# Gate/up product loop: fixed issue order on all five engines, deferred epilogues moved to the caller, and modulation weight loads issued one step earlier

A Trainium2 kernel in Tile, reviewed for correctness before it was run.

## The reference

~~~python
import math
import jax, jax.numpy as jnp
from jax import lax
import numpy as np
D_MODEL = 1024
BATCH = 1
SEQ = 1024
DEPTH = 2
HEAD_DIM = 64
GRID_W = 64
NA_HEADS = 4
SW_HEADS = 6
SW_KV_HEADS = 2
AX_HEADS = 6
AX_KV_HEADS = 2
MIX_WIDTH = (NA_HEADS + SW_HEADS + AX_HEADS) * HEAD_DIM
NA_WIN_ROWS = 8
NA_WIN_COLS = 16
SW_RADIUS = 128
BLOCK = 128
T5_BUCKETS = 32
T5_MAX_DIST = 128
ROPE_THETA = 10000.0
FFN_HIDDEN = ((8 * D_MODEL + 3 * 256 - 1) // (3 * 256)) * 256
IN_SPLITS = (NA_HEADS * HEAD_DIM, NA_HEADS * HEAD_DIM, NA_HEADS * HEAD_DIM,
             SW_HEADS * HEAD_DIM, SW_KV_HEADS * HEAD_DIM, SW_KV_HEADS * HEAD_DIM,
             AX_HEADS * HEAD_DIM, AX_KV_HEADS * HEAD_DIM, AX_KV_HEADS * HEAD_DIM)
IN_WIDTH = sum(IN_SPLITS)
GROUP_WIDTHS = (NA_HEADS * HEAD_DIM, SW_HEADS * HEAD_DIM, AX_HEADS * HEAD_DIM)
EPS = 1e-6
NEG_INF = -1e30
kernel_name = "hybrid_parallel_heads_encoder"
def rms_norm(x, g):
    xf = x.astype(jnp.float32)
    y = xf * lax.rsqrt(jnp.mean(xf * xf, axis=-1, keepdims=True) + EPS)
    return (y * g.astype(jnp.float32)).astype(x.dtype)
def split_cols(t, sizes):
    out = []
    start = 0
    for s in sizes:
        out.append(t[..., start:start + s])
        start += s
    return out
def neighborhood_attention(q, k, v, rpb):
    B, S, H, d = q.shape
    rows = S // GRID_W
    kh = min(NA_WIN_ROWS, rows)
    kw = NA_WIN_COLS
    qg = q.reshape(B, rows, GRID_W, H, d)
    kg = k.reshape(B, rows, GRID_W, H, d)
    vg = v.reshape(B, rows, GRID_W, H, d)
    cols = jnp.arange(GRID_W)
    col_start = jnp.clip(cols - kw // 2, 0, GRID_W - kw)
    col_idx = col_start[:, None] + jnp.arange(kw)[None, :]
    col_off = col_idx - cols[:, None] + (NA_WIN_COLS - 1)
    scale = d ** -0.5
    def one_row(r):
        rs = jnp.clip(r - kh // 2, 0, rows - kh)
        k_band = lax.dynamic_slice_in_dim(kg, rs, kh, axis=1)
        v_band = lax.dynamic_slice_in_dim(vg, rs, kh, axis=1)
        k_nb = k_band[:, :, col_idx]
        v_nb = v_band[:, :, col_idx]
        q_row = lax.dynamic_index_in_dim(qg, r, axis=1, keepdims=False)
        s = jnp.einsum('bqhd,brqwhd->bhqrw', q_row, k_nb).astype(jnp.float32) * scale
        row_off = rs + jnp.arange(kh) - r + (NA_WIN_ROWS - 1)
        bias = rpb[:, row_off[None, :, None], col_off[:, None, :]]
        s = s + bias[None].astype(jnp.float32)
        p = jax.nn.softmax(s.reshape(B, H, GRID_W, kh * kw), axis=-1)
        p = p.reshape(B, H, GRID_W, kh, kw).astype(v.dtype)
        return jnp.einsum('bhqrw,brqwhd->bqhd', p, v_nb)
    out = lax.map(one_row, jnp.arange(rows))
    return out.transpose(1, 0, 2, 3, 4).reshape(B, S, H * d)
def t5_bucket(rel):
    nb = T5_BUCKETS // 2
    ret = (rel > 0).astype(jnp.int32) * nb
    n = jnp.abs(rel)
    max_exact = nb // 2
    nf = jnp.maximum(n, max_exact).astype(jnp.float32)
    large = max_exact + (jnp.log(nf / max_exact) / math.log(T5_MAX_DIST / max_exact)
                         * (nb - max_exact)).astype(jnp.int32)
    large = jnp.minimum(large, nb - 1)
    return ret + jnp.where(n < max_exact, n, large)
def sliding_window_attention(q, k, v, sink, t5_table):
    B, S, H, d = q.shape
    G = k.shape[2]
    R = H // G
    nb = S // BLOCK
    scale = d ** -0.5
    qb = q.reshape(B, nb, BLOCK, G, R, d)
    def band(t):
        tb = t.reshape(B, nb, BLOCK, G, d)
        pad = jnp.zeros_like(tb[:, :1])
        tp = jnp.concatenate([pad, tb, pad], axis=1)
        return jnp.concatenate([tp[:, :-2], tp[:, 1:-1], tp[:, 2:]], axis=2)
    kb = band(k)
    vb = band(v)
    qpos = jnp.arange(BLOCK)
    kpos = jnp.arange(3 * BLOCK) - BLOCK
    rel = kpos[None, :] - qpos[:, None]
    bias = t5_table[t5_bucket(rel)].astype(jnp.float32)
    bias = jnp.transpose(bias, (2, 0, 1)).reshape(G, R, BLOCK, 3 * BLOCK)
    kabs = jnp.arange(nb)[:, None] * BLOCK + kpos[None, :]
    valid = (jnp.abs(rel) <= SW_RADIUS)[None] & ((kabs >= 0) & (kabs < S))[:, None, :]
    s = jnp.einsum('bnqgrd,bnkgd->bngrqk', qb, kb).astype(jnp.float32) * scale + bias
    s = jnp.where(valid[None, :, None, None], s, NEG_INF)
    sink_logits = jnp.broadcast_to(sink.reshape(G, R, 1, 1).astype(jnp.float32), s.shape[:-1] + (1,))
    p = jax.nn.softmax(jnp.concatenate([s, sink_logits], axis=-1), axis=-1)[..., :-1]
    o = jnp.einsum('bngrqk,bnkgd->bnqgrd', p.astype(v.dtype), vb)
    return o.reshape(B, S, H * d)
def axial_rope_tables(S):
    t = jnp.arange(S)
    row = (t // GRID_W).astype(jnp.float32)
    col = (t % GRID_W).astype(jnp.float32)
    axis_dim = HEAD_DIM // 2
    freqs = ROPE_THETA ** (-jnp.arange(0, axis_dim, 2, dtype=jnp.float32) / axis_dim)
    ang = jnp.stack([row[:, None] * freqs, col[:, None] * freqs], axis=1)
    return jnp.cos(ang), jnp.sin(ang)
def apply_axial_rope(x, cos, sin):
    B, S, H, d = x.shape
    xr = x.reshape(B, S, H, 2, 2, d // 4).astype(jnp.float32)
    x1 = xr[..., 0, :]
    x2 = xr[..., 1, :]
    c = cos[None, :, None]
    s = sin[None, :, None]
    out = jnp.stack([x1 * c - x2 * s, x2 * c + x1 * s], axis=-2)
    return out.reshape(B, S, H, d).astype(x.dtype)
def axial_attention(q, k, v, gq, gk):
    B, S, H, d = q.shape
    G = k.shape[2]
    R = H // G
    nb = S // BLOCK
    scale = d ** -0.5
    cos, sin = axial_rope_tables(S)
    q = apply_axial_rope(rms_norm(q, gq), cos, sin)
    k = apply_axial_rope(rms_norm(k, gk), cos, sin)
    qb = q.reshape(B, nb, BLOCK, G, R, d).transpose(1, 0, 2, 3, 4, 5)
    def one_block(qblk):
        s = jnp.einsum('bqgrd,bkgd->bgrqk', qblk, k).astype(jnp.float32) * scale
        p = jax.nn.softmax(s, axis=-1).astype(v.dtype)
        return jnp.einsum('bgrqk,bkgd->bqgrd', p, v)
    o = lax.map(one_block, qb)
    return o.transpose(1, 0, 2, 3, 4, 5).reshape(B, S, H * d)
def setup_inputs(seed: int = 0) -> dict:
    key = jax.random.key(seed)
    ks = jax.random.split(key, 18)
    D = D_MODEL
    L = DEPTH
    F = FFN_HIDDEN
    def nrm(k, shape, scale):
        return jax.random.normal(k, shape, jnp.float32) * scale
    return {
        "x": nrm(ks[0], (BATCH, SEQ, D), 1.0),
        "c": nrm(ks[1], (BATCH, D), 1.0),
        "w_mod": nrm(ks[2], (L, D, 6 * D), 0.5 * D ** -0.5),
        "b_mod": nrm(ks[3], (L, 6 * D), 0.01),
        "g_attn": 1.0 + nrm(ks[4], (L, D), 0.01),
        "w_in": nrm(ks[5], (L, D, IN_WIDTH), D ** -0.5),
        "rpb_na": nrm(ks[6], (L, NA_HEADS, 2 * NA_WIN_ROWS - 1, 2 * NA_WIN_COLS - 1), 0.1),
        "sink_sw": nrm(ks[7], (L, SW_HEADS), 0.5),
        "t5_table": nrm(ks[8], (T5_BUCKETS, SW_HEADS), 0.1),
        "gq_ax": 1.0 + nrm(ks[9], (L, HEAD_DIM), 0.01),
        "gk_ax": 1.0 + nrm(ks[10], (L, HEAD_DIM), 0.01),
        "g_group": 1.0 + nrm(ks[11], (L, MIX_WIDTH), 0.01),
        "w_o": nrm(ks[12], (L, MIX_WIDTH, D), MIX_WIDTH ** -0.5),
        "g_ffn": 1.0 + nrm(ks[13], (L, D), 0.01),
        "w_gu": nrm(ks[14], (L, D, 2 * F), D ** -0.5),
        "w_down": nrm(ks[15], (L, F, D), F ** -0.5),
        "g_final": 1.0 + nrm(ks[16], (D,), 0.01),
    }
def reference(x, c, w_mod, b_mod, g_attn, w_in, rpb_na, sink_sw, t5_table, gq_ax, gk_ax,
              g_group, w_o, g_ffn, w_gu, w_down, g_final):
    B, S, D = x.shape
    cond = jax.nn.silu(c)
    for l in range(DEPTH):
        mod = cond @ w_mod[l] + b_mod[l]
        sh_a, sc_a, gt_a, sh_f, sc_f, gt_f = [m[:, None, :] for m in split_cols(mod, (D,) * 6)]
        h = rms_norm(x, g_attn[l]) * (1 + sc_a) + sh_a
        proj = h @ w_in[l]
        qa, ka, va, qb, kb, vb, qc, kc, vc = split_cols(proj, IN_SPLITS)
        ya = neighborhood_attention(qa.reshape(B, S, NA_HEADS, HEAD_DIM),
                                    ka.reshape(B, S, NA_HEADS, HEAD_DIM),
                                    va.reshape(B, S, NA_HEADS, HEAD_DIM), rpb_na[l])
        yb = sliding_window_attention(qb.reshape(B, S, SW_HEADS, HEAD_DIM),
                                      kb.reshape(B, S, SW_KV_HEADS, HEAD_DIM),
                                      vb.reshape(B, S, SW_KV_HEADS, HEAD_DIM),
                                      sink_sw[l], t5_table)
        yc = axial_attention(qc.reshape(B, S, AX_HEADS, HEAD_DIM),
                             kc.reshape(B, S, AX_KV_HEADS, HEAD_DIM),
                             vc.reshape(B, S, AX_KV_HEADS, HEAD_DIM), gq_ax[l], gk_ax[l])
        ga, gb, gc = split_cols(g_group[l], GROUP_WIDTHS)
        y = jnp.concatenate([rms_norm(ya, ga), rms_norm(yb, gb), rms_norm(yc, gc)], axis=-1)
        x = x + gt_a * (y @ w_o[l])
        h = rms_norm(x, g_ffn[l]) * (1 + sc_f) + sh_f
        gate, up = split_cols(h @ w_gu[l], (FFN_HIDDEN, FFN_HIDDEN))
        x = x + gt_f * ((jax.nn.silu(gate) * up) @ w_down[l])
    return rms_norm(x, g_final)
_drawn_inputs = setup_inputs
def setup_inputs(seed=0):
    import zlib
    import numpy as np
    out = dict(_drawn_inputs(seed))
    spreads = {}
    factors = {'g_attn': 8.0,
     'rpb_na': 6.647,
     'sink_sw': 8.0,
     't5_table': 7.348,
     'gq_ax': 8.0,
     'gk_ax': 8.0,
     'g_group': 8.0,
     'g_ffn': 8.0,
     'g_final': 5.791}
    for name, (base, spread) in spreads.items():
        noise = np.random.default_rng([zlib.crc32(name.encode()), seed]).standard_normal(out[name].shape)
        drawn = base * np.exp(spread * noise) if base else spread * noise
        out[name] = __import__('jax').numpy.asarray(drawn.astype(out[name].dtype))
    for name, factor in factors.items():
        out[name] = (out[name] * factor).astype(out[name].dtype)
    return out
~~~

## The kernel before

This version passed the check below.

Parts that the change does not touch are left out, as marked.

~~~python
from contextlib import ExitStack
from itertools import chain
import numpy as np
import concourse.bass as bass
from concourse import mybir
from concourse._compat import with_exitstack
from concourse.masks import make_identity
F32 = mybir.dt.float32
F32R = mybir.dt.float32r
I32 = mybir.dt.int32
AF = mybir.ActivationFunctionType
ALU = mybir.AluOpType
AX = mybir.AxisListType
PSUM = bass.MemoryType.PSUM
DRAM = bass.MemoryType.DRAM
P = 128
D = 1024
S = 1024
KC = D // P
H = 512
FF = 2816
NF = FF // P
NB = NF // 2
EPS = 1e-6
MASKED = 1e30
BIG = 3.0e38
PS_T = 3
class Engine:
    def __init__(self, tc, engine):
        self.tc, self.engine = tc, engine
        self.pinned, self.last = False, None
    def __getattr__(self, name):
        op = getattr(self.engine, name)
        def issue(*args, **kwargs):
            ins = op(*args, **kwargs)
            if self.pinned:
                if self.last is not None:
                    self.tc.add_manual_dep(
# ... lines 39 to 59 left out
def trunk(ctx: ExitStack, tc, A, C, out):
# ... lines 61 to 63 left out
    )
    def pin(engines, on):
        for e in engines:
            e.pinned = on
    def open_pool(name, bufs=1, side="left", space=None):
# ... lines 69 to 73 left out
        cm = tc.tile_pool(**kw)
# ... lines 75 to 78 left out
    cp = ctx.enter_context(tc.tile_pool(name="const", bufs=1))
    wp = ctx.enter_context(tc.tile_pool(name="weights", bufs=1))
    dp = ctx.enter_context(tc.tile_pool(name="dram", bufs=1, space=DRAM))
    def pad(pl, size):
        pl.tile([P, size // 4], F32, name="pad", tag="pad")
# ... lines 84 to 86 left out
    identr = cp.tile([P, P], F32R, name="identr")
    id_cm, idp = open_pool("id")
    ident = idp.tile([P, P], F32, name="ident")
    make_identity(nc, ident)
    dve.tensor_copy(identr, ident)
    onesr = cp.tile([P, P], F32R, name="onesr")
# ... lines 93 to 96 left out
    epst = cp.tile([P, 1], F32, name="epst")
    dve.memset(epst, EPS)
    condT = cp.tile([P, KC], F32, name="condT")
    vecs = [cp.tile([P, 72], F32, name=f"vecs{l}") for l in range(2)]
    mods = [v[:, 0:48] for v in vecs]
    gsc = [v[:, 48:64] for v in vecs]
    sinkc = cp.tile([P, 12], F32, name="sinkc")
    xd = dp.tile([P, KC, S], F32, name="xd")
    qkd = dp.tile([8, 2, 2, 64, S], F32, name="qkd")
    zAd = dp.tile([4, P, 23, 64], F32, name="zAd")
    skA = [dp.tile([64, 1860], F32, name=f"skA{l}") for l in range(2)]
    rowB = dp.tile([6, 512], F32, name="rowB")
    skB = dp.tile([6, P, 512], F32, name="skB")
    gpd = dp.tile([P, 7 * NB, H], F32, name="gpd")
    def stage():
        return wp.tile([P, 1024], F32, name="wst", tag="wst", bufs=2)
    def parts(t, a):
        return t if a == 1 else t.rearrange("p (a b) -> p a b", a=a)
    def split_tile(st, a=1, hl=None, eng=None):
        pl, tag, bufs = hl or (wp, "whl", 8)
        hi = pl.tile([P, 1024], F32R, name="whi", tag=tag, bufs=bufs)
        lo = pl.tile([P, 1024], F32R, name="wlo", tag=tag, bufs=bufs)
# ... lines 119 to 135 left out
    C_COLS = [(1408, 1920)]
    V_COLS = [(512, 768), (1280, 1408), (1920, 2048)]
# ... lines 138 to 144 left out
    def mm3(ps, ah, al, bh, bl, first, last, **kw):
        pe.matmul(ps, ah, bh, start=first, stop=False, **kw)
        pe.matmul(ps, al, bh, start=False, stop=False, **kw)
        pe.matmul(ps, ah, bl, start=False, stop=last, **kw)
    def blocks(pl):
        return Blocks([pl.tile([P, S], F32, name="xb", tag=f"x{n}") for n in range(KC)])
# ... lines 151 to 153 left out
    PRODUCTS = (
# ... lines 155 to 157 left out
    DOWN = (
# ... lines 159 to 161 left out
    PLACE = {p[1]: i * NB for i, p in enumerate(DOWN)}
    def sub(out, a, b, eng=dve):
        eng.tensor_tensor(out=out, in0=a, in1=b, op=ALU.subtract)
    def a_parts(raws, sums, m, first, turn):
        def part(src):
            t = wp.tile([P, 2, 4, P], F32R, name="wpt", tag="whl", bufs=8)
# ... lines 168 to 187 left out
    class Ahead:
        def __init__(self, gen):
            self.gen, self.have = gen, []
        def fill(self, n=8):
            while len(self.have) < n:
                try:
                    self.have.append(next(self.gen))
# ... lines 195 to 199 left out
    def product(num, banks, bank, a, b, m):
        if num in (1, 2, 5):
            banks[bank] = psl.tile([P, 512], F32, name="ps_w", tag="mm")
        ps = banks[bank]
        for k in range(m):
            mm3(
                ps, a[0][:, k], a[1][:, k], b[0][:, k], b[1][:, k],
                num in (1, 2, 5) and k == 0, k == m - 1, skip_group_check=True,
            )
        return ps
# ... lines 210 to 230 left out
    def mod_step(l, g, k, acc, shared):
        pl, tag, bufs, width = shared
        for c0 in range(0, 1024, width):
            st = pl.tile([P, width], F32, name="wmt", tag=tag, bufs=bufs)
# ... lines 235 to 239 left out
    def mod_parts(c, shared):
        pl, tag, bufs, width = shared
        acc = going["acc"]
        hi = pl.tile([P, width], F32R, name="acch", tag=tag, bufs=bufs)
        lo = pl.tile([P, width], F32R, name="accl", tag=tag, bufs=bufs)
# ... lines 245 to 247 left out
    def mod_flush(psp):
# ... lines 249 to 252 left out
        if c0 == 0:
            going["sums"] = cp.tile([P, 8], F32, name="sums", tag="sums")
        sums = going["sums"]
        for o in range(0, width, H):
            ps = psp.tile([P, 4, P], F32, name="ps_mod", tag="mm")
            row = ps.rearrange("p a b -> p (a b)")
            pe.matmul(row, onesr, hi[:, o : o + H], start=True, stop=False)
            pe.matmul(row, onesr, lo[:, o : o + H], start=False, stop=True)
            d = acc[:, c0 + o : c0 + o + H].rearrange("p (a b) -> p a b", a=4)
            dve.tensor_tensor(out=d, in0=ps, in1=bc(ident[:, None, :], [P, 4, P]), op=ALU.mult)
# ... lines 263 to 269 left out
    def mod_stream(psp, shared, until):
        pl, tag, bufs, width = shared
        acc = None
        while todo and todo[0] < until:
            l, g = todo[0]
            first = going["step"]
            if first == 0:
                going["acc"] = cp.tile([P, 1024], F32, name="acc", tag="acc")
            acc = going["acc"]
            halves = [(k, c0) for k in range(first, KC) for c0 in range(0, 1024, width)]
            loads = {}
            def load(i):
                k, c0 = halves[i]
                st = loads[i] = pl.tile([P, width], F32, name="wmt", tag=tag, bufs=bufs)
                g0 = g * 1024 + c0
                sp.dma_start(st, A["w_mod"][l, k * P : (k + 1) * P, g0 : g0 + width])
            if halves:
                load(0)
                yield
            for i, (k, c0) in enumerate(halves):
                if i + 1 < len(halves):
                    load(i + 1)
                mod_add(k, acc[:, c0 : c0 + width], loads.pop(i))
                yield
            going["step"] = KC
            mod_parts(slice(0, width), shared)
            while going["step"]:
                yield
                yield
                yield
                mod_flush(psp)
            yield
    def square_sum(ntp, xt, half, bufs=2):
        ssq = ntp.tile([P, H], F32, name="ssq", tag="ssq", bufs=bufs)
        c = slice(half * H, (half + 1) * H)
        for n in range(KC):
# ... lines 306 to 308 left out
            sq = ntp.tile([P, H], F32, name="sq", tag="sq", bufs=2)
# ... lines 310 to 312 left out
    def rstd_cols(ssqs, width, nt, sp_, psp, tag="mm", newton=False):
        ps = psp.tile([P, 512], F32, name="ps_st", tag=tag)
        for j in range(nt):
            for i, s in enumerate(ssqs):
                pe.matmul(
# ... lines 318 to 320 left out
                    start=(i == 0),
                    stop=(i == len(ssqs) - 1),
                )
        r = sp_.tile([P, 8], F32, name="rstd", tag="rstd", bufs=2)
# ... lines 325 to 330 left out
    def inv_sqrt(r, total, width, sp_):
        n = r.shape[-1]
        x = sp_.tile([P, 2, 8], F32, name="isq", tag="isq", bufs=1)
# ... lines 334 to 349 left out
    def spread(r, j0, psp, tag="mm"):
        ps = psp.tile([P, 512], F32, name="ps_r", tag=tag)
# ... lines 352 to 360 left out
    def h_chunk(ntp, rows, xt, half, n, l, o, sh0, hh, hl, on_pool):
        c = slice(half * H, (half + 1) * H)
        t = ntp.tile([P, H], F32, name="nt", tag="nt", bufs=3)
# ... lines 364 to 379 left out
    def c_norm(t, ps, tile):
        cst = csts[t]
        if len(csts) < 8:
            rope_load(ccp)
        sq = tile("csq")
# ... lines 385 to 413 left out
    def c_norm_first(ps, csq, cq, r8):
        own = cp.tile([P, 1024], F32, name="ct0", tag="acc")
        places = {
            "csq": csq, "cq": cq, "ct1": own[:, 0:H], "ct2": own[:, H:S], "r8": r8,
        }
        steps = c_norm(0, ps, places.__getitem__)
        next(steps)
        return next(steps)
    ps_cm, psl = open_pool("ps0", bufs=8, space=PSUM)
    x_cm, xp = open_pool("x", side="left")
    xt = xp.tile([P, KC, S], F32, name="xt")
    h_cm, hp = open_pool("h", side="right")
    hh = hp.tile([P, KC, S], F32R, name="hh")
    hl = hp.tile([P, KC, S], F32R, name="hl")
# ... lines 428 to 431 left out
    def rope_load(pl):
        csts.append(pl.tile([P, 2, 64], F32, name="cst", tag="cst", bufs=5))
        sp.dma_start(csts[-1], C["rope"][(len(csts) - 1) * P : len(csts) * P])
    def gains_load(pl, l):
        g8 = pl.tile([P, 8, 64], F32, name="g8")
# ... lines 437 to 444 left out
    def x_load(half, j):
        t = stp.tile([P, D], F32, name="xn", tag="xn", bufs=4)
# ... lines 447 to 457 left out
    def x_turn(half, xn, ns, engines):
        c = slice(half * H, (half + 1) * H)
        for n in ns:
            ps = psl.tile([P, 512], F32, name="ps_x", tag="mm")
# ... lines 462 to 469 left out
    def load_vecs(l):
        v = stp.tile([72, P], F32, name="v72", tag="v72", bufs=2)
# ... lines 472 to 476 left out
    def turn_vecs(l, v):
        pst = psl.tile([P, 512], F32, name="pst", tag="mm")
# ... lines 479 to 481 left out
    def gm_load(i):
        gm = gms[i] = stp.tile([P, 4, 2, 2 * P], F32, name="gm", tag="gm", bufs=3)
# ... lines 484 to 488 left out
    def gemv_half(i):
        p, s = i // 2, i % 2
        gm = gms.pop(i).rearrange("p k g n -> p k (g n)")
        if s == 0:
            gas[p] = stp.tile([P, 4 * P], F32, name="ga", tag="ga", bufs=2)
            gps[p] = psl.tile([P, 4 * P], F32, name="ps_mod", tag="mm")
        ga, row = gas[p], gps[p][0:1]
        for k in range(3):
            mod_add(4 * s + k, ga, gm[:, k])
        pe.matmul(row, condT[:, 4 * s + 3 : 4 * s + 4], gm[:, 3], start=(s == 0), stop=False)
        if s:
            pe.matmul(row, ones, ga, start=False, stop=True)
            gas[p] = stp.tile([1, 4 * P], F32, name="gr", tag="gr", bufs=1)
            act.copy(gas[p], row)
    def gemv_turn(p):
        ps = gps[p] = psl.tile([P, 4], F32, name="ps_m", tag="mm")
# ... lines 505 to 518 left out
    def h_blocks(half, rows, ns):
        c = slice(half * H, (half + 1) * H)
        ts = {}
        for n in ns:
            t = ts[n] = stp2.tile([P, H], F32, name="nt", tag="nt", bufs=3)
# ... lines 524 to 558 left out
    NE = 2
    T0 = 4
    wC, wcs = [], []
    pin((pe, act, dve, sp), True)
    c8 = stp.tile([KC, P], F32, name="c8")
    sp.dma_start(c8, A["c"][0].rearrange("(k p) -> k p", p=P))
    xns = [[x_load(0, j) for j in range(4)], []]
    v0, v1 = load_vecs(0), load_vecs(1)
    oneh = ccp.tile([32, 512], F32R, name="oneh")
# ... lines 568 to 572 left out
    rxs = [stp2.tile([P, 4], F32, name="rx", tag="rx", bufs=2) for _ in range(2)]
    act.activation(c8, c8, AF.Silu)
    idle = psl.tile([P, 4, P], F32, name="ps_idle", tag="mm")
    def keep_busy(n):
        for _ in range(n):
            pe.matmul(idle, identr, bc(identr[:, None, :], [P, 4, P]), start=True, stop=True)
    pst = psl.tile([P, 512], F32, name="pst", tag="mm")
    pe.transpose(pst[:, :KC], c8, ident[:KC, :KC])
# ... lines 581 to 587 left out
    rb = stp2.tile([P, H], F32, name="rb")
# ... lines 589 to 609 left out
    pssC = [psl.tile([P, 512], F32, name="ps_c", tag="mm") for _ in range(T0)]
# ... lines 611 to 630 left out
    t5 = ccp.tile([32, 6], F32, name="t5")
    sp.dma_start(t5, A["t5_table"])
    mB = ccp.tile([6, 512], F32, name="mB")
# ... lines 634 to 655 left out
    gm = stp.tile([P, 2048], F32, name="gm", tag="gm", bufs=3)
# ... lines 657 to 660 left out
    for l in range(2):
        sp.dma_start(
            skA[l], bc(A["rpb_na"][l].rearrange("h i d -> (h i d)")[None, :], [64, 1860])
        )
    pin((pe, act, dve, sp), False)
    close(s2_cm)
    dve.tensor_scalar(out=sinkc, in0=sinkc, scalar1=-1.0, scalar2=None, op0=ALU.mult)
    close(st_cm)
    for l in range(2):
# ... lines 670 to 677 left out
        def qk_tile():
            return qkp.tile([P, 5, S], F32R, name="qk", tag="qk", bufs=2)
# ... lines 680 to 682 left out
        def ab_proj(w, half):
            c = slice(half * H, (half + 1) * H)
            ps = psl.tile([P, 512], F32, name="ps_ab", tag="mm")
# ... lines 686 to 688 left out
        def ab_split(oc, half, ps, pl):
            c = slice(half * H, (half + 1) * H)
            o = pl.tile([P, 2, H], F32R, name="qko", tag="qko", bufs=2)
# ... lines 692 to 704 left out
        def tokens_proj(name, ws, ts):
            pss = {t: psl.tile([P, 512], F32, name=name, tag="mm") for t in ts}
# ... lines 707 to 718 left out
        def ct_tile(name):
            if name == "r8":
                return ct.tile([P, 8], F32, name="r8", tag="r8", bufs=1)
            tag, bufs = ("cq", 2) if name == "cq" else ("t1", 5)
            return ct.tile([P, 512], F32, name=name, tag=tag, bufs=bufs)
        def c_split(t1):
            qn = ct.tile([P, 2, 5, 2, 64], F32R, name="qn", tag="qn", bufs=3)
# ... lines 726 to 736 left out
        def c_turn(t, qn):
            ts_ = slice(t * P, (t + 1) * P)
            for g in range(2):
                pq = psl.tile([P, 4, P], F32R, name="pq", tag="mm")
# ... lines 741 to 748 left out
            pk = psl.tile([P, 2, P], F32R, name="pk", tag="mm")
# ... lines 750 to 763 left out
        def bias_rows():
            ps = psl.tile([P, 512], F32, name="ps_b", tag="mm")
# ... lines 766 to 774 left out
        if l == 0:
            t5h = ct.tile([32, 2, 6], F32R, name="t5h")
# ... lines 777 to 780 left out
        def v_stage(kp):
            if kp < 2:
                st = stage()
            elif kp == 2:
                st = ct.tile([P, 1024], F32, name="wsv")
            else:
                st = cp.tile([P, 1024], F32, name="wsv", tag="acc")
# ... lines 788 to 790 left out
        def v_split_w(eng):
            wV.append(split_tile(vst.pop(0), 2, eng=eng))
        pin((dve, act, pool), True)
        norm = {}
        for t in range(10):
            while abs_:
                ab_split(*abs_.pop(0), ct)()
            if t in (2, 3, 6, 7):
# ... lines 799 to 821 left out
            if t == 6:
                v_split_w(pool)
                v_split_w(dve)
            if l == 0 and t == 3:
                bias_rows()
        pin((dve, act, pool), False)
        close(ct_cm)
        close(cc_cm)
        vs_cm, vsp = open_pool("vs", side="left")
        vs = vsp.tile([P, 8, 8, P], F32R, name="vs")
        ab_cm, ab = open_pool("ab", side="left")
        pin((pe, act, dve, sp, pool), True)
        v_proj(2)
        v_proj(3)
        wst = [w_ab(l, NE), w_ab(l, NE + 1)]
        mA = ab.tile([P, 64], F32, name="mA")
        sp.dma_start(mA, C["maskA"])
        zs = {}
        def z_load(h):
            z = ab.tile([P, 16, 64], F32, name="zt", tag="zt", bufs=1)
# ... lines 842 to 857 left out
        def z_inner(h):
# ... lines 859 to 861 left out
            sp.dma_start(zAd[h, :, 14:23, :], z[:, 2:11, :])
        z_steps = [(what, h) for h in range(4) for what in (z_load, z_table, z_inner)]
        def z_step():
            if z_steps:
                what, h = z_steps.pop(0)
                what(h)
        wm = (ab, "wm", 3, 1024)
        sums_due = []
        def mod_one():
            l_, g = todo[0]
            k = going["step"]
            if k == 0:
                going["acc"] = cp.tile([P, 1024], F32, name="acc", tag="acc")
# ... lines 875 to 877 left out
            if k == KC - 1:
                todo.pop(0)
                hi, lo = (
                    wp.tile([P, 1024], F32R, name=f"acc{p}", tag="whl", bufs=8) for p in "hl"
# ... lines 882 to 885 left out
        def mod_sum():
            l_, g, hi, lo = sums_due.pop(0)
            sums = cp.tile([P, 8], F32, name="sums", tag="sums")
            own = wp.tile([P, 1024], F32, name="own", tag="whl", bufs=8)
            for o in (0, H):
                ps = psl.tile([P, 4, P], F32, name="ps_mod", tag="mm")
                row = ps.rearrange("p a b -> p (a b)")
                pe.matmul(row, onesr, hi[:, o : o + H], start=True, stop=False)
                pe.matmul(row, onesr, lo[:, o : o + H], start=False, stop=True)
                d = own[:, o : o + H].rearrange("p (a b) -> p a b", a=4)
                dve.tensor_tensor(out=d, in0=ps, in1=bc(ident[:, None, :], [P, 4, P]), op=ALU.mult)
# ... lines 897 to 917 left out
        def c_scores(h, j, c, pr, rs):
            g = qkC[h // 3]
            s = psS.tile([P, 1024], F32, name="sC", tag="S")
            for kb in range(2):
                ks = slice(kb * 512, (kb + 1) * 512)
                for i in range(2):
# ... lines 924 to 926 left out
                    )
            dve.tensor_reduce(out=rs[:, c : c + 1], in_=s, axis=AX.X, op=ALU.max, negate=True)
            act.activation(
                pr, s, AF.Exp, bias=rs[:, c : c + 1], accum_out=rs[:, 2 + c : 3 + c]
# ... lines 931 to 935 left out
        def early_scores():
            p = len(first_pairs)
            if p == 0:
                prs = [
                    wp.tile([P, 1024], F32, name="pr", tag="whl", bufs=8),
                    cp.tile([P, 1024], F32, name="pr", tag="acc"),
# ... lines 942 to 944 left out
            rs = ab.tile([P, 8], F32, name=f"rs{p}")
# ... lines 946 to 949 left out
        for oc in range(NE, 8):
            w = wab
            for half in range(2):
                if half == 0 and oc < 7:
                    wab = split_tile(wst.pop(0), KC, eng=dve)
                scored = early_scores() if oc == 7 else None
# ... lines 956 to 958 left out
                if scored:
                    scored()
                if half == 0 and oc < 6:
                    wst.append(w_ab(l, oc + 2))
                i = 2 * (oc - NE) + half
# ... lines 964 to 969 left out
        store(act)
        pin((pe, act, dve, sp, pool), False)
        close(ab_cm)
        close(h_cm)
        close(ps_cm)
        y_cm, yp = open_pool("y", side="right")
        y = yp.tile([P, 8, S], F32, name="y")
# ... lines 977 to 979 left out
        def zA_tile():
            return atp.tile([P, 24, 64], F32, name="zA", tag="zA", bufs=2)[:, 0:23, :]
        def bz_tile():
            return atp.tile([P, 384], F32, name="bz", tag="bz", bufs=2)
        def gss_tile():
            return atp.tile([P, S], F32, name="gss", tag="gss", bufs=1)
# ... lines 986 to 989 left out
        def edges_make():
            for _ in range(2):
                e = atp.tile([P, 2, 2, 256], F32R, name="edge", tag="edge", bufs=2)
# ... lines 993 to 1000 left out
        def edge_ap(e, z, left, right):
            flat = e[:, z, :, :].rearrange("p e q -> p (e q)")
            if left and right:
                return flat.rearrange("p (a q) -> p a q", a=4)[:, 0:4:3, :]
            return flat[:, None, 0:128] if left else flat[:, None, 384:512]
        def pt_tile():
            return wp.tile([P, 4, 256], F32R, name="pt", tag="whl", bufs=8)
        def pr_tile():
            return atp.tile([P, 1024], F32, name="pr", tag="pr", bufs=6)
        def rs_tile():
            return atp.tile([P, 16], F32, name="rs", tag="rs", bufs=8)
        def t_tile():
            return psT.tile([P, 4, P], F32, name="T", tag="T")
# ... lines 1014 to 1016 left out
        class Pair:
# ... lines 1018 to 1022 left out
            def products(self, movs, part):
                if part == 0:
                    if self.p % 2 == 0:
                        open_pv[0] = psV.tile([P, H], F32, name="pv", tag="V")
                    self.pvt = open_pv[0]
                cols = slice((self.p % 2) * 256, (self.p % 2) * 256 + 256)
                half = (len(movs) + 1) // 2
                for n, (kc, a, b) in enumerate(movs):
                    if (n < half) != (part == 0):
                        continue
                    for i, mv in enumerate((a, b)):
                        pe.matmul(
                            self.pvt[:, cols], vs[:, kc, self.vh, :], mv,
                            start=(n == 0 and i == 0), stop=(n == len(movs) - 1 and i == 1),
                        )
                if part and self.p % 2:
                    self.combine()
            def combine(self):
# ... lines 1041 to 1043 left out
                t = atp.tile([P, H], F32, name="cmb", tag="cmb", bufs=1)
# ... lines 1045 to 1053 left out
        class PairC(Pair):
# ... lines 1055 to 1062 left out
            def turn(self, c):
# ... lines 1064 to 1066 left out
                for kb in range(2):
                    T = t_tile()
# ... lines 1069 to 1096 left out
        class PairA(Pair):
# ... lines 1098 to 1104 left out
            def qk(self, c):
                rs, z, j = self.rs, self.hd.z, 2 * self.p + c
                s = psS.tile([P, 2, 512], F32, name="sA", tag="S")
# ... lines 1108 to 1137 left out
            def turn(self, c):
                if c == 0:
                    self.pt = [pt_tile() for _ in range(2)]
                T = t_tile()
                o = P if self.inner and c == 0 else 0
                for i in range(4):
                    pe.transpose(
# ... lines 1145 to 1148 left out
                if c and self.inner:
                    e = self.e = next_edge()
                    T = t_tile()
                    pe.transpose(T[:, 0, :], self.pr[0][:, 0:P], ident)
                    pe.transpose(T[:, 1, :], self.pr[1][:, 512:640], ident)
                    split_pt(
                        T[:, 0:2, :], edge_ap(e, 0, True, True), edge_ap(e, 1, True, True)
                    )
            def pv(self, part):
# ... lines 1158 to 1181 left out
        class PairB(Pair):
# ... lines 1183 to 1192 left out
            def qk(self, c):
                rs, p, sk = self.rs, self.p, self.sk
                if c == 0:
                    self.s = psS.tile([P, 2, 512], F32, name="sB", tag="S")
# ... lines 1197 to 1214 left out
            def turn(self, c):
                pr = self.pr
                T = t_tile()
# ... lines 1218 to 1251 left out
        def norm_sum(chunks, ss, last, half):
# ... lines 1253 to 1257 left out
            sq = atp.tile([P, H], F32, name="gsq", tag="rb", bufs=2)
            act.activation(sq, y[:, n, c], AF.Square)
            pool.tensor_tensor(out=ss[:, c], in0=ss[:, c], in1=sq, op=ALU.add)
        def norm_scale(chunks, r, psp, tag, engines):
            todo = []
            for half, eng in enumerate(engines):
                c = slice(half * H, (half + 1) * H)
                ps = spread(r, 4 * half, psp, tag=tag)
                rb = atp.tile([P, H], F32, name="rb", tag="rb", bufs=2)
# ... lines 1267 to 1282 left out
        NK, NS = 6, 4
# ... lines 1284 to 1324 left out
        N = len(stream)
        pairs = {}
        AHEAD, AHEAD_B = 3, 5
        pin((pool,), True)
        made, done = 0, len(first_pairs)
        for n in range(-AHEAD - 1, N + 1):
            ahead = AHEAD if n + AHEAD < 40 else AHEAD_B
            begin = range(done, min(n + ahead + 1, N))
            for i in range(2):
                if 0 <= n < N:
                    pairs[n].turn(i)
                while unfinished:
                    unfinished.pop(0)()
                if 0 <= n - 1 < N:
# ... lines 1339 to 1342 left out
            done = max(done, min(begin.stop, made))
            while made < min(N, n + ahead + 2):
                for key, make in preload.get(made, []):
                    heads[key] = make()
                pairs[made] = stream[made][0]()
                made += 1
            for what in later.pop(n, []):
                what()
            if n == 50:
                yq = qk_tile()
# ... lines 1353 to 1361 left out
            if n == 60:
                t2 = [psS.tile([P, 2, H], F32, name="ps_o", tag="S") for _ in range(2)]
# ... lines 1364 to 1371 left out
            for end, (chunks, width) in norms.items():
                if begins[end] <= m <= end and (m - begins[end]) % 8 == 7:
                    i = (m - begins[end]) // 8
                    if end not in gss:
                        gss[end] = gss_tile()
                    for half in range(2):
                        what = lambda a=(chunks, gss[end], i, half): norm_sum(*a)
                        if m == N - 1:
                            what()
                        else:
                            later.setdefault(n + 1 + half, []).append(what)
                    if m == end and end < N - 1:
                        def stats(end=end, width=width, n=n, chunks=chunks):
                            r = rstd_cols([gss[end]], width, 8, atp, psT, tag="T", newton=True)
                            def scale():
                                todo = norm_scale(chunks, r, psT, "T", (pool, pool))
                                for i, what in enumerate(todo):
                                    later.setdefault(n + 9 + i, []).append(what)
                            later.setdefault(n + 8, []).append(scale)
                        later.setdefault(n + 5, []).append(stats)
        pin((pool,), False)
        close(psV_cm)
        close(psT_cm)
# ... lines 1395 to 1399 left out
        def w_ahead(n):
            while due and len(wq) < n:
                kind, i = due.pop(0)
                if kind == "row":
# ... lines 1404 to 1409 left out
        pss += [psl.tile([P, 512], F32, name="ps_o", tag="mm") for _ in range(NS, NK)]
# ... lines 1411 to 1415 left out
        for ki in range(5):
# ... lines 1417 to 1424 left out
            if ki == 2:
                r = rstd_cols([gss[N - 1]], norms[N - 1][1], 8, atp, psl, newton=True)
            if ki == 3:
                for what in norm_scale(norms[N - 1][0], r, psl, "mm", (dve, pool)):
                    what()
                yb = [
                    atp.tile([P, 3, H], F32R, name="yb", tag="zA", bufs=2) for _ in range(2)
# ... lines 1432 to 1435 left out
        pss += [psl.tile([P, 512], F32, name="ps_o", tag="mm") for _ in range(NK, KC)]
# ... lines 1437 to 1454 left out
        y1 = [y1p.tile([P, 8, H], F32R, name=f"y1{i}") for i in range(2)]
# ... lines 1456 to 1471 left out
        def h_tiles(pl, names):
            for b in names:
                hb[b] = [pl.tile([P, 4, H], F32R, name=f"h{b}{p}") for p in "hl"]
# ... lines 1475 to 1495 left out
        for i, n in enumerate((6, 7, 0, 1, 2, 3, 4, 5)):
# ... lines 1497 to 1499 left out
            ps = psl.tile([P, 512], F32, name="ps_o", tag="mm")
# ... lines 1501 to 1524 left out
        def x_tile(n, shape, name):
            return xp.tile(shape, F32, name=name, tag=f"x{n}")
        def gu_raw(q):
            b, up = q // 2, q % 2
            c0 = up * FF + 2 * b * P
            raws = []
            for i in range(2):
                if q % 2:
                    t = x_tile(2 + i, [P, 4, 2 * P], "wr")
                else:
                    t = wp.tile([P, 4, 2 * P], F32, name="wr", tag="wst", bufs=2)
# ... lines 1536 to 1544 left out
        def gu_parts():
            raws = raw0
            for q in range(NF):
                after = gu_raw(q + 1) if 0 < q < NF - 1 else None
                yield from a_parts(raws, gu_sums, 4, q >= EARLY, turn)
                raws = after or gu_raw(1)
        sg, quads = {}, {}
        put_off = []
        def gu_product(q, p, a):
            num, b, bank = p
            up = q % 2
            t = quads.setdefault(q, {})
            ps = product(num, t, bank, a, hb[b], 4)
            e, o = sg.get(q // 2, (None, None))
            lo, hi = slice(0, H), slice(H, S)
            def take(key, out=None):
                if num == 1 and 5 <= q < EARLY:
                    out = spare[:, (q - 5) * H : (q - 4) * H]
                if out is None:
                    tag, bufs = ("u4", 1) if (q, num) == (4, 1) else ("u", 4)
                    out = ffp.tile([P, H], F32, name="u", tag=tag, bufs=bufs)
                t[key] = out
                act.copy(out, ps)
            def add(key):
                dve.tensor_tensor(out=t[key], in0=t[key], in1=ps, op=ALU.add)
            def done(dst, src, eng=dve):
                if up:
                    eng.tensor_tensor(out=dst, in0=dst, in1=src, op=ALU.mult)
                else:
                    act.activation(dst, src, AF.Silu)
            def done_later(*a):
                put_off.append(lambda: done(*a))
            waiting = put_off[:]
            put_off.clear()
            if num == 1:
                take("11")
            elif num == 2:
                add("11")
                if e is not None:
                    done_later(e[:, lo], t["11"], pool)
            elif num == 6:
                take("12", None if up else e[:, hi])
            elif num == 5:
                take("22", None if up else o[:, hi])
            elif num == 7:
                take("x")
                t22 = t["22"]
                pool.tensor_tensor(out=t22, in0=t22, in1=t["x"], op=ALU.add)
                done_later(o[:, hi], t["22"], pool)
            elif num == 3:
                add("12")
                done_later(e[:, hi], t["12"], pool)
            else:
                done(o[:, lo], ps)
            for what in waiting:
                what()
            if num == 4 and up:
                steps.append(g_steps(q // 2, e, o))
        steps = []
        def g_steps(b, e, o):
            b11, b12, b21, b22 = (t[:, i * H : (i + 1) * H] for t in (e, o) for i in range(2))
            def put(name, src):
                sp.dma_start(gpd[:, PLACE[name] + b, :], src)
            due = {
                3: lambda: [put(*a) for a in (("11", b11), ("22", b22), ("21", b21))],
                9: lambda: sub(b11, b12, b11),
# ... lines 1611 to 1616 left out
        def g_step():
            if steps:
                steps[0].pop(0)()
                if not steps[0]:
                    steps.pop(0)
        def g_finish(pairs):
            while len(steps) > pairs:
                g_step()
        def gu_start(b):
            g_finish(1)
            sg[b] = [x_tile(4 + 2 * (b % 2) + i, [P, S], "sg") for i in range(2)]
        def first_cols(c0):
            rows = w_gu[:, c0 : c0 + P].rearrange("(k h p) n -> h p k n", h=2, p=P)
# ... lines 1630 to 1632 left out
        dsh = ffp.tile([P, 4], F32, name="dsh")
        for i in range(4):
            sub(dsh[:, i : i + 1], shift(2 * i + 1), shift(2 * i))
        EARLY = 7
        early = [first_cols(q % 2 * FF + q // 2 * 2 * P) for q in range(4)]
        raw0 = None
        spare = cp.tile([P, 1024], F32, name="spare", tag="acc")
        def t2_part(i, rows):
# ... lines 1641 to 1647 left out
            t2 = ntp.tile([P, H], F32, name="t2", tag=tag, bufs=bufs)
# ... lines 1649 to 1679 left out
            if q == 1:
                t3_part(0, *bs[0])
                t4_part(0, *bs[0])
            if q == EARLY - 2:
                ahead.fill(5)
        for part in (t3_part, t4_part):
            for q in range(1, 4):
                part(q, *bs[q])
        pin([sp], True)
        for q in range(NF):
            if q % 2 == 0:
                gu_start(q // 2)
            if q == NF - 1:
                pin([act], True)
            up, e = q % 2, sg[q // 2][0][:, 0:H]
            for i, p in enumerate(PRODUCTS[2 if q < EARLY else 0 :]):
                gu_product(q, p, ahead.get())
                if q < EARLY and i == 3 + up:
                    if up:
                        pool.tensor_tensor(out=e, in0=e, in1=quads[q]["11"], op=ALU.mult)
                    else:
                        act.activation(e, quads[q]["11"], AF.Silu)
                ahead.fill()
                g_step()
                if q >= EARLY:
                    next(mods_due, None)
        for _ in mods_due:
            pass
        close(ff_cm)
        pad(ntp, 448)
        close(nt_cm)
        close(hb_cm)
        close(ha_cm)
        def out_turn(half, j, nh):
            t0 = half * H + j * P
            ps = psl.tile([P, 4, P], F32, name="ps_f", tag="mm")
# ... lines 1716 to 1718 left out
        def out_scale(half, j, nh, ps, r):
            t0 = half * H + j * P
            c = slice(nh * H, (nh + 1) * H)
            o = fnp.tile([P, H], F32, name="o", tag="o", bufs=10)
            if nh and j < 3:
                act.activation(o, ps, AF.Copy, scale=r[:, j : j + 1])
                pool.tensor_tensor(out=o, in0=o, in1=gf[:, c], op=ALU.mult)
# ... lines 1726 to 1735 left out
        W = {}
# ... lines 1737 to 1741 left out
        def w_first(name, t, pl):
            W[name, t] = pl.tile([P, H], F32, name=f"w{name}", tag=f"w{name}{t}")
            sp.dma_start(parts(W[name, t], 4), w_load(name, t))
        NU = 7 * NB
        raw = {}
        def b_load(i):
            n = min(2, NU - 2 * i)
            t = wp.tile([P, 2, H], F32, name="graw", tag="wst", bufs=2)
# ... lines 1750 to 1752 left out
        A_SRC = ("11", "12", "11", "21", "11", "22", "12")
        def units():
            for u in range(NU):
                i, t = divmod(u, NB)
                both = []
                for src in (W[A_SRC[i], t], raw.pop(u)):
                    d = wp.tile([P, 2, H], F32R, name="wpt", tag="whl", bufs=8)
# ... lines 1760 to 1762 left out
        due = {}
        def at_unit(u, what):
            due.setdefault(u, []).append(what)
        def x_back(n, half):
            c = slice(half * H, (half + 1) * H)
# ... lines 1768 to 1795 left out
        ahead.fill(4)
        pin([act], False)
        b_load(2)
        acc_a = [psl.tile([P, 512], F32, name="ps_d", tag="mm") for _ in range(4)]
# ... lines 1800 to 1808 left out
        def square(n, half, tag, bufs):
            sq = ntp.tile([P, H], F32, name="sq", tag=tag, bufs=bufs)
# ... lines 1811 to 1838 left out
        for u in range(NU):
            i, t = divmod(u, NB)
            num, _, bank = DOWN[i]
            for what in due.get(u, ()):
                what()
            ahead.fill(4)
            if u % 2 == 0 and (u + 6) // 2 <= (NU - 1) // 2:
                b_load((u + 6) // 2)
            for _ in range(3 if steps else 0):
                g_step()
            if u == 5:
                xt = blocks(xp)
            if t == 0 and num == 2:
                acc_b = [psl.tile([P, 512], F32, name="ps_d", tag="mm") for _ in range(4)]
            banks = acc_a if bank == "a" else acc_b
            a, b = ahead.have.pop(0)
            for j in range(4):
                js = slice(j * P, (j + 1) * P)
                mm3(
                    banks[j], a[:, 0, js], a[:, 1, js], b[:, 0], b[:, 1],
                    num in (1, 2, 5) and t == 0, t == NB - 1, skip_group_check=True,
                )
            next(beside, None)
            if u >= NU - 2 and not last_layer:
                if u == NU - 2:
                    wC = []
                wC.append(split_w(w_in_src(1, C_COLS, len(wC)), 2, eng=dve))
            if t < NB - 1:
                continue
            m, half = {
                1: (0, 0), 2: (0, 0), 6: (0, 1), 7: (1, 1), 4: (1, 0), 5: (1, 1), 3: (0, 1),
            }[num]
            for j in range(4):
                residual(banks[j], 2 * j + m, slice(half * H, half * H + H), 40)
            if num == 4:
                close(w2_cm)
                close(w1_cm)
                if last_layer:
                    fn_cm, fnp = open_pool("fin", side="right")
                    gf = fnp.tile([P, D], F32, name="gf")
                    sp.dma_start(gf, bc(A["g_final"][None, :], [P, D]))
                else:
                    h_cm, hp = open_pool("h", side="right")
                    hh = hp.tile([P, KC, S], F32R, name="hh")
                    hl = hp.tile([P, KC, S], F32R, name="hl")
                    cc_cm, ccp = open_pool("cc", side="right")
                    csts.clear()
                    g8 = gains_load(ccp, 1)
                    for n in range(KC):
                        at_unit(57 + 2 * n, lambda n=n: spill(0, [n]))
                beside = chain(early_half(), odd_squares())
        for _ in beside:
            pass
        pin([sp], False)
        pin((act, dve), not last_layer)
        for n in range(0, KC, 2):
            square_add(odd[0], n, 1)
# ... lines 1896 to 1907 left out
        pssC = [psl.tile([P, 512], F32, name="ps_c", tag="mm") for _ in range(T0)]
# ... lines 1909 to 1917 left out
        first_t1 = c_norm_first(
            pssC[0],
            *(ntp.tile([P, H], F32, name="sq", tag="sq", bufs=2) for _ in range(2)),
            ntp.tile([P, 8], F32, name="r8", tag="rstd", bufs=2),
        )
        close(wb_cm)
        pin((act, dve), False)
        close(nt_cm)
    close(x_cm)
# ... lines 1927 to 1960 left out
_INS = [
# ... lines 1962 to 1964 left out
def kernel(**inputs):
    import concourse.bacc as _bacc
    import concourse.tile as _tile
    from concourse.bass_utils import run_bass_kernel_spmd as _run
    nc = _bacc.Bacc("TRN2", target_bir_lowering=False, num_devices=1)
    arrays, A, C = {}, {}, {}
    for name in _INS:
        a = np.ascontiguousarray(inputs[name])
        arrays[f"in_{name}_dram"] = a
        A[name] = nc.dram_tensor(
            f"in_{name}_dram", a.shape, mybir.dt.from_np(a.dtype), kind="ExternalInput"
        ).ap()
    for name, a in _constants().items():
        arrays[f"const_{name}_dram"] = a
        C[name] = nc.dram_tensor(
            f"const_{name}_dram", a.shape, mybir.dt.from_np(a.dtype), kind="ExternalInput"
        ).ap()
    out = nc.dram_tensor("out_0_dram", (1, S, D), F32, kind="ExternalOutput").ap()
# ... lines 1983 to 1987 left out
~~~

## The change

The gate/up loop now holds `sp`, `pe`, `act`, `dve` and `pool` to program order, so that the scheduler cannot let side work overtake the matmul stream. The epilogues put off by one product move out of `gu_product`. `finish_later` runs them after `ahead.fill()`, so that preparing the next operands goes first, and the start of a pair's `g_steps` passes through the same queue. `mod_stream` primes two weight tiles and requests tile i+2 directly after tile i has been consumed, which starts each DMA one trip sooner.

~~~diff
--- before.py
+++ after.py
@@ -284,13 +284,14 @@
                 g0 = g * 1024 + c0
                 sp.dma_start(st, A["w_mod"][l, k * P : (k + 1) * P, g0 : g0 + width])
             if halves:
                 load(0)
+                load(1)
                 yield
             for i, (k, c0) in enumerate(halves):
-                if i + 1 < len(halves):
-                    load(i + 1)
                 mod_add(k, acc[:, c0 : c0 + width], loads.pop(i))
+                if i + 2 < len(halves):
+                    load(i + 2)
                 yield
             going["step"] = KC
             mod_parts(slice(0, width), shared)
             while going["step"]:
@@ -1573,10 +1574,8 @@
                 else:
                     act.activation(dst, src, AF.Silu)
             def done_later(*a):
                 put_off.append(lambda: done(*a))
-            waiting = put_off[:]
-            put_off.clear()
             if num == 1:
                 take("11")
             elif num == 2:
                 add("11")
@@ -1595,12 +1594,11 @@
                 add("12")
                 done_later(e[:, hi], t["12"], pool)
             else:
                 done(o[:, lo], ps)
-            for what in waiting:
-                what()
-            if num == 4 and up:
-                steps.append(g_steps(q // 2, e, o))
+        def finish_later(n):
+            while len(put_off) > n:
+                put_off.pop(0)()
         steps = []
         def g_steps(b, e, o):
             b11, b12, b21, b22 = (t[:, i * H : (i + 1) * H] for t in (e, o) for i in range(2))
             def put(name, src):
@@ -1684,26 +1682,31 @@
                 ahead.fill(5)
         for part in (t3_part, t4_part):
             for q in range(1, 4):
                 part(q, *bs[q])
-        pin([sp], True)
+        pin((sp, pe, act, dve, pool), True)
         for q in range(NF):
             if q % 2 == 0:
                 gu_start(q // 2)
-            if q == NF - 1:
-                pin([act], True)
             up, e = q % 2, sg[q // 2][0][:, 0:H]
             for i, p in enumerate(PRODUCTS[2 if q < EARLY else 0 :]):
+                n = len(put_off)
                 gu_product(q, p, ahead.get())
+                new = len(put_off) - n
                 if q < EARLY and i == 3 + up:
                     if up:
                         pool.tensor_tensor(out=e, in0=e, in1=quads[q]["11"], op=ALU.mult)
                     else:
                         act.activation(e, quads[q]["11"], AF.Silu)
                 ahead.fill()
+                finish_later(new)
+                if p[0] == 4 and up:
+                    put_off.append(lambda b=q // 2: steps.append(g_steps(b, *sg[b])))
                 g_step()
                 if q >= EARLY:
                     next(mods_due, None)
+        finish_later(0)
+        pin((pe, dve, pool), False)
         for _ in mods_due:
             pass
         close(ff_cm)
         pad(ntp, 448)
~~~

## The check

The check is the build for the chip, then a run in the instruction-level simulator with its race detector on. The run must end, and the outputs must be finite and agree with the reference within bounds. The ways it can end:

A. it passes
B. a data race: two accesses to the same memory (SBUF, PSUM or DRAM) that nothing orders, a PSUM bank conflict among them
C. a semaphore race: a wait that different increments can meet, or an increment or clear that is not ordered with a wait and can change what the wait sees
D. deadlock or hang: instructions wait on each other for ever, whether the build finds the cycle, the simulator stops, or the run times out
E. NaN or inf turns up in an output or on the way
F. wrong values: finite, but they differ from the reference by more than the check allows
G. a read of memory that was never written or still holds another tile's data, or an access out of bounds
H. the build refuses the kernel: no space, an operand or instruction that the hardware rules do not allow, or a check of the builder such as low-precision accumulation
I. the chip stops the program with an error

## The review, before the run

**`sg` tiles (tags x4..x7): the highest risk.** Pair b and pair b+2 share their slots through `x_tile(4 + 2 * (b % 2) + i, ...)`. The old pair's last accesses are its `g_steps`: three puts at step 3, `sub(b11, b12, b11)` at step 9, and more in lines not shown. The only guard is `g_finish(1)` in `gu_start`, which drains until one list is left.

Product 4 must come last in `PRODUCTS`. Products 2, 7 and 3 defer work, the old code had no flush after the loop, and 5 and 6 must precede 7.

- Before: product 4 of the up half appended pair b-1's list at once. At `gu_start(b)`, where `steps` still held [b-2, b-1], `g_finish(1)` completed b-2.
- After: the append is itself deferred by `put_off.append(lambda b=q // 2: steps.append(...))`. It runs in `finish_later` of the next product, which is after `gu_start(b)`. `steps` then holds only b-2, its length is 1, and nothing is drained.

Next comes whether b-2 has run out by itself. One `g_step` runs per product, and q < 7 has only five products. Besides three raw blocks, `gpd` needs four differences. Step 9 makes one alone, so three subtractions and their puts should follow. The length L is therefore about 13 or 14; the exact value is hidden.

With L = 14:
- q = 2, 3 give 10 steps, so pair 0 has 4 left at `gu_start(2)`.
- q = 4, 5 give 10 more: 4 finish pair 0 and 6 go to pair 1. At `gu_start(3)`, pair 1 still has steps 6..13, including every subtraction.

At q = 6 the gate's product 6 issues `act.copy` into `e[:, hi]`, the first write of the new x6 tile. It needs the release of pair 1's x6, which waits for pair 1's `sub` on `dve`. That step 9 is issued at the end of i = 3. Before it, product 3 (i ≤ 3) issues `add("12")` on `dve`, which reads the `e[:, hi]` that `act` is to write.

`dve` is now pinned, so the subtraction cannot overtake the add. The cycle is: act copy → slot release → dve sub → (program order) dve add → act copy. With L = 13 the step-10 subtraction closes the same loop. Without the new pins, `dve` could have run the subtraction first.

**Deferred epilogues.** `new = len(put_off) - n` keeps exactly the current product's entry, so older ones run one product later, as before. Early calls have `e` None, so nothing is left over. Each lambda captures its own `up`, tiles and `b`. `finish_later(0)` flushes the tail. Safe.

**End of loop.** Pair 10's list is appended before the down phase. At three steps per unit, and if no steps of pair 9 are left ahead of it, its step 3 is issued at u = 1. `b_load(5)`, which reads unit 10, is issued at u = 4. If so, the order of write and read is kept.

**`mod_stream`.** At most two `wmt` tiles are live, as before. `load(i + 2)` follows `mod_add(k, ...)` of tile i, so two slots suffice even with `sp` pinned. `load(1)` needs two entries in `halves`. The flush loop suggests width 512, which always gives an even count. A width of 1024 with one remaining row would raise an index error; unlikely.

**PSUM.** Products 1, 2 and 5 open banks and the rest accumulate; `start` flags and bank order are untouched. The cross-engine collision rule on the Trainium skill's page "PSUM — Partial Sum Buffer" is still met by the scheduler's dependencies.

**Operand tiles.** `ahead.fill()` still follows the product that frees a `whl` slot, so pinned order agrees with reuse there.

**Pins released.** `pe`, `dve` and `pool` are released after the loop; `act` and `sp` are released later, as before. Fine.

**Numerics.** No arithmetic or rounding changes.

The least trusted place is `gu_start`'s `g_finish(1)` against the deferred `steps.append`, under the pin on `act` and `dve`.

Chances: A 0.13, B 0.01, C 0.01, D 0.79, E 0.01, F 0.01, G 0.02, H 0.02, I 0.00

Forecast: D

## The result

The version deadlocked.

~~~text
DeadlockException: Deadlock detected!
Tile u_6844 (needed by I-6845, InstTensorCopy from kernel.py::35) is waiting for a slot of tag 'u' (without tag= or offset=, a tile's tag is its name) of pool 'ffn' (bufs=4); all of that tag's slots are held by u_6459, u_6503, u_6561, u_6606.
Tile wr_6945 (needed by I-6946, InstDMACopy from kernel.py::35) is waiting for a slot of tag 'wst' of pool 'weights' (bufs=2); all of that tag's slots are held by wr_6780, wr_6782.
If the tiles on a line above must be live at the same time, raise bufs= for their tag or give some of them another tag.
  line 1986, in kernel: with _tile.TileContext(nc) as tc:
~~~

## The repair

A later version passed the same check. Against the failing version:

~~~diff
--- before.py
+++ after.py
@@ -1615,19 +1615,19 @@
         def g_step():
             if steps:
                 steps[0].pop(0)()
                 if not steps[0]:
                     steps.pop(0)
         def g_finish(pairs):
             while len(steps) > pairs:
                 g_step()
         def gu_start(b):
-            g_finish(1)
+            g_finish(0)
             sg[b] = [x_tile(4 + 2 * (b % 2) + i, [P, S], "sg") for i in range(2)]
         def first_cols(c0):
             rows = w_gu[:, c0 : c0 + P].rearrange("(k h p) n -> h p k n", h=2, p=P)
             return split_w(
                 lambda v: [(v[:, 4 * i : 4 * i + 4], rows[i]) for i in range(2)], KC, eng=dve
             )
         dsh = ffp.tile([P, 4], F32, name="dsh")
         for i in range(4):
             sub(dsh[:, i : i + 1], shift(2 * i + 1), shift(2 * i))
@@ -1678,32 +1678,39 @@
             if q == 1:
                 t3_part(0, *bs[0])
                 t4_part(0, *bs[0])
             if q == EARLY - 2:
                 ahead.fill(5)
         for part in (t3_part, t4_part):
             for q in range(1, 4):
                 part(q, *bs[q])
         pin((sp, pe, act, dve, pool), True)
+        def early_first(q):
+            e = sg[q // 2][0][:, 0:H]
+            if q % 2:
+                eng = dve if q == 1 else pool
+                eng.tensor_tensor(out=e, in0=e, in1=quads[q]["11"], op=ALU.mult)
+            else:
+                act.activation(e, quads[q]["11"], AF.Silu)
+        first_due = {(0, 1): (0,), (0, 4): (1,), (1, 0): (2, 3), (4, 1): (4,), (4, 4): (5,), (6, 1): (6,)}
         for q in range(NF):
-            if q % 2 == 0:
+            if q % 2 == 0 and q != 2:
                 gu_start(q // 2)
-            up, e = q % 2, sg[q // 2][0][:, 0:H]
+            if q == 0:
+                gu_start(1)
+            up = q % 2
             for i, p in enumerate(PRODUCTS[2 if q < EARLY else 0 :]):
                 n = len(put_off)
                 gu_product(q, p, ahead.get())
                 new = len(put_off) - n
-                if q < EARLY and i == 3 + up:
-                    if up:
-                        pool.tensor_tensor(out=e, in0=e, in1=quads[q]["11"], op=ALU.mult)
-                    else:
-                        act.activation(e, quads[q]["11"], AF.Silu)
                 ahead.fill()
+                for early_q in first_due.get((q, i), ()):
+                    early_first(early_q)
                 finish_later(new)
                 if p[0] == 4 and up:
                     put_off.append(lambda b=q // 2: steps.append(g_steps(b, *sg[b])))
                 g_step()
                 if q >= EARLY:
                     next(mods_due, None)
         finish_later(0)
         pin((pe, dve, pool), False)
         for _ in mods_due:
~~~

## Which parts matter

Each of these was run through the same check:

- only the part of the repair at lines 1624 to 1624 (from `g_finish(1)`) of the failing version: deadlocked, as before
- the repair without its part at lines 1624 to 1624 (from `g_finish(1)`) of the failing version: deadlocked ("DeadlockException: Deadlock detected! / Tile sg_7192 (needed by I-7206, InstTensorCopy from kernel.py::35) is waiting for a slot of tag 'x4' of pool 'x' (bufs=1); all of that tag's slots are held by sg_6774. / Tile wr_7250 (needed by I-7251, InstDMACopy from kernel.py::35) is waiting for a slot of tag 'x3' of pool 'x' (bufs=1); all of that tag's slots are held by wr_7047.")

## Why

**The tiles.** Tag `u` has four slots. In `take`, the product-1 result `t["11"]` goes to `spare` for `5 <= q < EARLY` and to tag `u4` for `(q, num) == (4, 1)`. The early results of q = 0 to 3 therefore use `u`. Products 1 and 2 of q < 7 are done before the main loop, which uses `PRODUCTS[2 ...]` for those q. The loop thus starts with all four `u` slots holding `quads[0..3]["11"]`.

**The first new `u` tile.** At q = 0, products 6 and 5 copy into `e[:, hi]` and `o[:, hi]`. Products 3 and 4 take nothing. Only product 7 runs `take("x")`, whose `act.copy(out, ps)` needs a slot. The order in `PRODUCTS` is not printed, but it can be bounded. Product 7 uses `t["22"]` from product 5, and product 4 must be last because the old code had no flush after the loop. So product 7 falls on trip i = 3 at the latest.

**The release.** The loop's reader of `quads[0]["11"]` is `act.activation(e, quads[q]["11"], AF.Silu)` at `i == 3`. `gu_product` is called above it in the trip, so the copy comes first in code order in any of these cases.

**The cycle.** The new `pin((sp, pe, act, dve, pool), True)` makes `act` keep code order.
- The copy (earlier) waits for a `u` slot.
- The first slot can only come free after the activation (later).
- The pin puts the activation behind the copy.

The other holders do not help. The reader of q = 1 is a `pool` multiply whose `in0=e` comes from that same activation. The reader of q = 2 is a later `act` instruction, and that of q = 3 multiplies into its result. This accounts for the first line of the message: four holders and a waiting `InstTensorCopy`.

Before the change, `act` was pinned in this loop only from `q == NF - 1`. The activation needs only results made before the loop, so the scheduler could run it first.

The second line concerns `wr` in `wst`, a load waiting for an older pair of raw tiles. The repair leaves that tag alone, so it is most likely a consequence of the stopped engines.

**The repair.** `early_first` and `first_due` move the reads ahead of the copies.
- `(0, 1): (0,)` frees the first slot before trip 2.
- At q = 1 products 6, 5 and 7 each take a `u` tile. `(0, 4): (1,)` and `(1, 0): (2, 3)` free three more slots, where the failing code freed none before i = 4.
- The reads of q = 2 and 3 write pair 1's `sg` tile, which is why `gu_start(1)` moves to q = 0.

This cures the cycle; the pins stay.

**The second fault.** `steps.append` is now deferred past `gu_start`, so at that point `steps` holds one list fewer and `g_finish(1)` drains nothing. The repair without `g_finish(0)` deadlocked on `x4`: an `act`-style copy waited for a new `sg` tile while an older one held the slot. `g_finish(0)` issues every step of the lists then in `steps` before new tiles are asked for. Alone it deadlocked as before, so both parts are needed.

**Left as they were.** The `mod_stream` prefetch and `finish_later` itself remain unchanged in the version that passed.

**Not settled.** The exact route of the `x4` cycle is open: its message also shows a `wr` load stuck on `x3`, and the step lists are not fully printed. It is also open whether the entries for q = 4, 5 and 6, or `dve` for q = 1, are needed.

## On a chip

The build raised the exception, so no program exists to run. If this order were emitted with the copy's wait for a slot, `act` would hang: the Trainium skill's page "TensorE: Matmul & The Clock Gate" says ScalarE is strict FIFO, so the copy could never be passed by the activation that frees its slot.

## The review in hindsight

The letter was right, and so was the mechanism: a slot whose release is pinned behind work that itself waits for that slot. The place was not the one that failed first. The review named "`gu_start`'s `g_finish(1)` against the deferred `steps.append`". The leave-one-out run shows that this is a real second fault, but the first message is about tag `u`.

The review never counted `u`. Under "Deferred epilogues" it closed the early calls with "so nothing is left over". That holds for `put_off`, but those calls leave four `u` tiles live. The printed lines were enough: `bufs` of 4 in `take`, `5 <= q < EARLY`, `(q, num) == (4, 1)`, and the read at `i == 3 + up` placed after `gu_product`. The review had already derived that 5 and 6 precede 7 and that 4 is last, which puts the copy before the read.

It also placed its own cycle at `gu_start(3)` on x6. It let pair 0 pass with "4 finish pair 0" and did not test the `act.copy` at q = 4 against those four remaining steps. The run of the partial repair reports `x4`, the tag of even pairs. That run starts pair 1 earlier, so it does not fix the trip in the reviewed version.

## What to carry to other kernels

When a change fixes the issue order of an engine that the scheduler used to reorder, list every tile tag with a bounded number of slots and write down, at each new tile, which slots are held and on which engine their last accesses sit. If every held slot can be freed only by an instruction that the pins put behind the one waiting for a slot, directly or through another engine, that is a deadlock, even though the unpinned version built. Include tiles filled before the loop starts, and go on after the first cycle: here two separate ones had to be removed.
